# A change to a kernel

A Trainium2 kernel in raw Bass. Each change is traced through the code before it is run; then its result is given, and at the end why.

## The inputs

From the reference program:

~~~python
D_MODEL = 1024
BATCH = 1
SEQ = 512
DEPTH = 1
D_CONV = 1024
CONV_K = 31
D_RNN = 1280
LRU_HEADS = 16
LRU_BLOCK = D_RNN // LRU_HEADS
LRU_CONV_K = 4
LRU_C = 8.0
D_FF = ((int(math.ceil(8 * D_MODEL / 3)) + 255) // 256) * 256
IN_SPLITS = (2 * D_CONV, D_RNN, D_RNN, D_MODEL, D_MODEL)
D_IN = sum(IN_SPLITS)
EPS = 1e-6
D_FF_2 = 2816
N_MOD = 9
GLA_HEADS = 4
GLA_DK = D_MODEL // 2
GLA_DV = D_MODEL
GLA_HK = GLA_DK // GLA_HEADS
GLA_HV = GLA_DV // GLA_HEADS
GLA_RANK = 16
GLA_TAU = 16.0
GLA_CHUNK = 64
FOX_HEADS = 16
FOX_HD = D_MODEL // FOX_HEADS
FOX_W = FOX_HEADS * FOX_HD
Q_BLOCK = 128
SPLITS = (GLA_DK, GLA_DK, GLA_DV, GLA_RANK, GLA_DV, FOX_W, FOX_W, FOX_W, FOX_HEADS, D_MODEL, D_MODEL)
IN_COLS = 2 * GLA_DK + 2 * GLA_DV + GLA_RANK + 3 * FOX_W + FOX_HEADS + 2 * D_MODEL
_drawn_inputs = setup_inputs
def setup_inputs(seed=0):
    out = dict(first_inputs(seed))
    for name, value in second_inputs(seed + 1).items():
        if name != "x":
            out[name + "_2"] = value
    return out
def setup_inputs(seed=0):
    import zlib
    import numpy as np
    out = dict(_drawn_inputs(seed))
    spreads = {}
    factors = {'norm1_g': 4.742,
     'b_in': 2.683,
     'conv_dw_b': 10.443,
     'conv_ln_g': 28.54,
     'conv_ln_b': 29.64,
     'conv_b_out': 20.989,
     'lru_conv_b': 3.307,
     'lru_ba': 29.467,
     'lru_bx': 25.29,
     'norm2_g': 11.569,
     'norm_f_g': 2.668,
     'g_post_2': 3.064,
     'b_a_2': 4.912,
     'b_f_2': 52.408,
     'g_gla_2': 64.879,
     'w_pb_2': 4.3}
    for name, (base, spread) in spreads.items():
        noise = np.random.default_rng([zlib.crc32(name.encode()), seed]).standard_normal(out[name].shape)
        drawn = base * np.exp(spread * noise) if base else spread * noise
        out[name] = __import__('jax').numpy.asarray(drawn.astype(out[name].dtype))
    for name, factor in factors.items():
        out[name] = (out[name] * factor).astype(out[name].dtype)
    return out
~~~

## The kernel

This version passes the check below. Parts that the changes do not touch are left out, as marked.

~~~python
from contextlib import ExitStack
import concourse.bass as bass
from concourse import mybir
F32 = mybir.dt.float32
F32R = mybir.dt.float32r
I32 = mybir.dt.int32
U8 = mybir.dt.uint8
ACT = mybir.ActivationFunctionType
ALU = mybir.AluOpType
AX_X = mybir.AxisListType.X
ds = bass.ds
P = 128
T = 512
D = 1024
KD = D // P
D_RNN = 1280
KR = D_RNN // P
# ... lines 18 to 20 left out
FA, FB = 12, 10
PAD, LPAD = TAPS - 1, LTAPS - 1
EPS = 1e-6
GLA_HEADS, GLA_V = 4, 256
FOX_HEADS, FOX_HD = 16, 64
# ... lines 26 to 31 left out
def make_plan():
# ... lines 33 to 39 left out
    for name, panels, tiles in order:
# ... lines 41 to 44 left out
    p, t, panels, tiles = plan["rv"]
# ... lines 46 to 52 left out
COLS = {}
NCOLS = 0
# ... lines 55 to 59 left out
    COLS[_n] = (NCOLS, _c)
    NCOLS += _c
FILL_A = {n: 8 * i for i, n in enumerate(["h1", "u2", "mix", "hf1", "hf2", "hmix2", "ob", "hf3"])}
FILL_B = {}
# ... lines 64 to 66 left out
    FILL_B[_n] = _b
    _b += _c
NORM = {n: i for i, n in enumerate(["n1", "ln", "n2", "nf", "post1", "pre2", "post2", "pre3", "post3"])}
# ... lines 70 to 79 left out
def build(nc, stream, ada, xT, cols_d, consts_d, masks_d, wa2_d, out, spill_ga, spill_gb, spill_rv):
    ctx = ExitStack()
    with ctx:
# ... lines 83 to 91 left out
        b_hi = sb("b_hi", [P, FA, T], F32R)
        b_lo = sb("b_lo", [P, FA, T], F32R)
        U_ST, X_ST = PAD + T, LPAD + T
        XR0 = (KD + 1) * U_ST
        X0 = XR0 + (KR + 1) * X_ST
        S0 = X0 + KR * T
        G_END = S0 + 9 * T
        G = sb("G", [P, G_END])
        sq = sb("sq", [P, 2, T])
        tmp = sb("tmp", [P, 2, T])
        cols = sb("cols", [P, NCOLS])
        consts = sb("consts", [P, 2, P])
        ones = sb("ones", [P, P])
# ... lines 105 to 109 left out
        lru_c = sb("lru_c", [P, 2, 10])
        lru_t = sb("lru_t", [P, 4, 10])
        ident = consts[:, 0, :]
        tri = consts[:, 1, :]
        def col(name, k):
            at, n = COLS[name]
            return cols[:, at + k:at + k + 1] if isinstance(k, int) else cols[:, ds(k + at, 1)]
        def tiles(at, n):
            return G[:, at:at + n * T].rearrange("p (n t) -> p n t", t=T)
        X = tiles(X0, KD)
        U = G[:, 0:XR0].rearrange("p (n t) -> p n t", t=U_ST)
        XR = G[:, XR0:X0].rearrange("p (n t) -> p n t", t=X_ST)
# ... lines 122 to 128 left out
        Y = tiles(0, KD)
        A5 = [AR[:, 0, :], AR[:, 1, :], G[:, KD * T:(KD + 1) * T], sq[:, 0, :], sq[:, 1, :]]
        ADA = G[:, 0:ADA_SLOTS * D].rearrange("p (n t) -> p n t", t=D)
        ADA_SUM = G[:, KD * T + 2 * D:KD * T + 3 * D]
        SIL = tiles(KD * T + 3 * D, 2)
        QK = tiles(0, 8)
        LA = tiles(8 * T, 4)
        VA = G[:, 12 * T:20 * T].rearrange("p (n t) -> p n t", t=D)
        B0 = X0 + KD * T
        BC, KC, EE, EB, KQ, AD = (G[:, B0 + i * T:B0 + (i + 1) * T] for i in range(6))
# ... lines 139 to 141 left out
        LT = tiles(B0, 5)
        wa2 = G[0:16, B0 + 5 * T:B0 + 6 * T]
        RESET, LOW = sq[:, 0, :], sq[:, 1, :]
        E2 = [KC, EE]
        ONH = G[:, 0:8 * T].rearrange("p (h t e) -> p h t e", h=GLA_HEADS, e=GLA_V)
        R2 = G[:, B0:B0 + 8 * T].rearrange("p (n t) -> p n t", t=D)
        VB = VA
        OB = G[:, 0:8 * T].rearrange("p (n t) -> p n t", t=D)
# ... lines 150 to 158 stand in the diff
        bank += [pair[:, 0:T], pair[:, T:2 * T]]
        ADA_ACC = pair[:, :]
        AUX, BCAST = bank[4], bank[5]
# ... lines 162 to 167 left out
        b_val, b_hi_w, opb = sem("b_val"), sem("b_hi_w"), sem("opb")
        ld_x = [sem(f"ld_x_{i}") for i in range(4)]
        ld_c, ld_m, ld_w2, ld_ga, ld_gb, ld_x2 = (sem(f"ld_{n}") for n in ("c", "m", "w2", "ga", "gb", "x2"))
        vchain = sem("vchain")
        achain = sem("achain")
        const_ready = sem("const_ready")
        sq_ready = sem("sq_ready")
        sq_summed = sem("sq_summed")
        pair_ready = sem("pair_ready")
# ... lines 177 to 190 left out
        lam_e, silc = sem("lam_e"), sem("silc")
# ... lines 192 to 205 left out
        gate2 = sem("gate2")
# ... lines 207 to 211 left out
        class Steps:
            def __init__(self, eng, s):
                self.eng, self.s, self.n, self.i, self.per = eng, s, 0, None, 0
            def next(self, ins):
                self.n += 1
                ins.then_inc(self.s, 1)
                self.eng.wait_ge(self.s, self.n if self.i is None else self.i * self.per + self.n)
# ... lines 219 to 224 left out
            def begin(self, i, per):
                self.i, self.per, self.at = i, per, self.n
            def end(self, turns):
                assert self.n - self.at == self.per, (self.n - self.at, self.per)
                self.n += self.per * (turns - 1)
                self.i = None
        def wait_used(eng, name, i, s):
            eng.wait_ge(used, i * per_turn(name)[0] + (PLAN[name][0] + s + 1 + SRING))
        def wait_evac(eng, name, i, j):
            t = PLAN[name][1] + j
            eng.wait_ge(evac[t % 4], i * per_turn(name)[1] + (t // 4 + 2))
        def bank_of(name, j):
            return bank[(PLAN[name][1] + j) % 4]
        def evac_of(name, j):
            return evac[(PLAN[name][1] + j) % 4]
        block = ctx.enter_context(nc.Block())
        @block.sync
        def _(sp):
            def load(base, i, s):
                p = base + s
                sp.wait_ge(lo_done, i * 8 + (p + 1))
                src = stream[p] if isinstance(i, int) else stream[ds(i * 8 + p, 1)].rearrange("a p c -> p (a c)")
                sp.dma_start(raw[:, p % RING, :], src).then_inc(raw_landed[p % RING], 16)
# ... lines 248 to 273 left out
            for k in range(KD):
                sp.wait_ge(x_ready, X_FINAL + k + 1)
                sp.dma_start(out[:, k, :], X[:, k, :]).then_inc(out_done, 16)
            sp.wait_ge(out_done, 16 * KD)
        @block.gpsimd
        def _(pool):
# ... lines 280 to 291 left out
            def add_pairs(norm):
                for j in range(4):
                    pool.wait_ge(sq_ready, 8 * norm + 2 * j + 2)
                    pool.tensor_tensor(PAIRS[:, j, :], SQ8[:, 2 * j, :], SQ8[:, 2 * j + 1, :], ALU.add)\
                        .then_inc(pair_ready, 1)
            def add_up(norm, k):
                pool.wait_ge(sq_ready, 8 * norm + k + 1)
                if k == 1:
                    pool.tensor_tensor(SQ_ACC, sq[:, 0, :], sq[:, 1, :], ALU.add).then_inc(sq_summed, 2)
                else:
                    pool.wait_ge(sq_summed, 8 * norm + k)
                    pool.tensor_tensor(SQ_ACC, SQ_ACC, sq[:, k % 2, :], ALU.add).then_inc(sq_summed, 1)
            pool.wait_ge(const_ready, 1)
            at = 0
            for norm, stage, K in (("n1", "win", 0), ("n2", "mix", KD), ("post1", "dn2b", FB), ("pre2", "qka", 0),
                                   ("post2", "wout", KD),
                                   ("pre3", "gu3a", 0), ("post3", "dn3b", FB)):
                if K:
                    for k in range(1, KD - 1):
                        to = min(PLAN[stage][0] + ((k + 1) * K - 1) // 4 + 1 + AHEAD, NPANELS)
                        low_run(at, to)
                        add_up(NORM[norm], k)
                        at = to
# ... lines 315 to 321 stand in the diff
                        to = PLAN[stage][0] + 8 * (k + 4)
                        low_run(at, to)
                        at = to
# ... lines 325 to 327 left out
                        pool.tensor_tensor(SQ_ACC, U[:, 0, PAD:U_ST] if k == 1 else SQ_ACC, U[:, k, PAD:U_ST], ALU.add)\
# ... lines 329 to 331 left out
        def _(act):
            own = Steps(act, achain)
            def split(name, i, s):
# ... lines 335 to 340 left out
                act.activation(whi[:, p % SRING, :], raw[:, p % RING, :], ACT.Copy).then_inc(hi_done, 1)
            def tick(name, i, s, n=2):
                for x in range(s, s + n):
                    split(name, i, x + AHEAD)
            def square(norm, k, value):
# ... lines 346 to 353 stand in the diff
                        tick(name, 0, max(k - 4, 0), 1)
                    act.wait_ge(a_val, val + k + 1)
                    if shift is None:
                        act.activation(a_hi[:, k, :], tmp[:, k % 2, :], ACT.Copy).then_inc(a_hi_w, 1)
                    else:
                        act.activation(a_hi[:, k, :], tmp[:, k % 2, :], ACT.Identity, bias=shift(k)).then_inc(a_hi_w, 1)
# ... lines 360 to 369 left out
            def gates_turn(name, i, begun=0):
                for pr in range(2):
# ... lines 372 to 374 left out
                    act.activation(SIL[:, pr, :], bank_of(name, 2 * pr)[:, :], ACT.Silu)\
                       .then_inc(evac_of(name, 2 * pr), 1)
                    wide_tick(name, i, 2 * pr + 1)
                    wait_evac(act, name, i, 2 * pr + 1)
                    act.activation(b_hi[:, ds(i * 2 + pr, 1), :].rearrange("p a t -> p (a t)"), tmp[:, pr, :],
                                   ACT.Copy).then_inc(b_hi_w, 1)
            def ffn_down(name, K, norm, copy):
                for m in range(KD):
                    packed_tick(name, m, K)
                    if copy:
                        wait_used(act, name, 0, ((m + 1) * K - 1) // 4)
                        act.activation(Y[:, m, :], bank_of(name, m)[:, :], ACT.Copy).then_inc(evac_of(name, m), 1)
# ... lines 387 to 389 left out
            def ffn(n, norm):
# ... lines 391 to 393 left out
                ffn_down(f"dn{n}b", FB, norm, False)
            for j in range(4):
                act.dma_start(X[:, 2 * j:2 * j + 2, :], xT[:, 2 * j:2 * j + 2, :]).then_inc(ld_x[j], 16)
            act.dma_start(consts[:, :, :], consts_d).then_inc(ld_c, 16)
            act.dma_start(cols[:, :], cols_d).then_inc(ld_c, 16)
            act.dma_start(G[:, 0:8 * P], masks_d.rearrange("p a b -> p (a b)")).then_inc(ld_m, 16)
            act.wait_ge(const_ready, 1)
# ... lines 401 to 407 stand in the diff
            act.activation(small[:, 7, 0:8], cols[:, COLS["c_2"][0]:COLS["c_2"][0] + 8], ACT.Silu).then_inc(silc, 1)
            for s in range(AHEAD):
                split("win", 0, s)
            round_a("h1", 0, name="win")
# ... lines 412 to 453 left out
            def lru_gates(half, some=range(5)):
                name = f"gates{half}"
                for m in some:
                    if half:
                        act.wait_ge(lru_done, m + 1)
                    for w in range(2):
# ... lines 460 to 465 left out
                        act.activation(R5[:, m, :] if w == 0 else IG[:, n % 2, :], bank_of(name, o)[:, :], ACT.Sigmoid,
                                       bias=col("lru_bx" if w else "lru_ba", n)).then_inc(evac_of(name, o), 1)
            def lru_decay(half):
                for m in range(5):
                    n = 5 * half + m
                    wait_evac(act, f"gates{half}", 0, 2 * m)
                    act.activation(A5[m], R5[:, m, :], ACT.Exp, scale=lru_c[:, 0, n:n + 1]).then_inc(achain, 1)
                    own.n += 1
                    act.wait_ge(achain, own.n)
                    act.activation(R5[:, m, :], R5[:, m, :], ACT.Tanh, scale=lru_c[:, 1, n:n + 1]).then_inc(decay, 1)
# ... lines 476 to 529 left out
            def softplus_step(func, scale, bias):
                for h in range(5):
                    rows = slice(0, P) if h < 4 else slice(32, 48)
                    src = LT[rows, h, :] if func != ACT.Abs else (LA[rows, h, :] if h < 4 else LOW[rows, :])
# ... lines 534 to 614 left out
            def keep_qk(i, j):
                act.activation(QF[:, j % 4, :], bank_of("qkb", j)[:, :], ACT.Copy,
                               scale=FOX_HD ** -0.5 if j % 2 == 0 else 1.0).then_inc(evac_of("qkb", j), 1)
# ... lines 618 to 625 left out
            for m in range(KD):
                act.wait_ge(b_val, m + 1)
                act.activation(b_hi[:, m, :], tmp[:, m % 2, :], ACT.Copy).then_inc(b_hi_w, 1)
            def fox_turn(i, next_qk):
                for u in range(17):
                    if u < 16:
                        n = (u % 4 + 1) * P
                        act.wait_ge(fox_m, i * 16 + (u + 1))
                        act.wait_ge(fox_t, i * 16 + (u + 1))
                        act.activation(PR[:, u % 2, 0:n], bank[6 + u % 2][:, 0:n], ACT.Exp,
                                       bias=small[:, 6, u % 4:u % 4 + 1], accum_out=small[:, 5, u % 4:u % 4 + 1])\
                           .then_inc(fox_p, 1)
                    if u:
                        w = u - 1
                        n = (w % 4 + 1) * P
                        act.wait_ge(fox_t, i * 16 + (w + 3))
                        act.wait_ge(fox_o, i * 16 + (w + 1))
# ... lines 643 to 648 stand in the diff
                    for j in (6, 7):
                        wait_used(act, "qkb", i, 2 * j + 1)
                        keep_qk(i, j)
            with act.Fori(0, FOX_HEADS // 4 - 1) as i:
                fox_turn(i, True)
# ... lines 654 to 674 stand in the diff
                act.activation(Y[:, m, :], bank_of("wout", m)[:, :], ACT.Copy).then_inc(evac_of("wout", m), 1)
                wait_evac(act, "wout", 0, m)
                square(NORM["post2"], m, Y[:, m, :])
            for k in range(KD):
                act.wait_ge(x_ready, 2 * KD + k + 1)
                pair_square(k, X[:, k, :])
            round_a("hf3", 48, lambda k: mods[:, 48 + k:49 + k], "gu3a")
            ffn(3, NORM["post3"])
        @block.tensor
        def _(pe):
            def panel(name, i, s, ks, out_ps, ops, first, last, q0=0, done=True, ready=None):
                p = PLAN[name][0] + s
                pe.wait_ge(lo_done, i * per_turn(name)[0] + (p + 1 + RING))
                hi, lo = ops
                for q, k in enumerate(ks):
                    if ready:
                        pe.wait_ge(ready[0], ready[1] + k + 1)
                    c = slice((q0 + q) * P, (q0 + q + 1) * P)
                    w_hi, w_lo = whi[:, p % SRING, c], wlo[:, p % SRING, c]
                    pe.matmul(out_ps, w_hi, hi[:, k, :], start=first and q == 0, stop=False)
                    pe.matmul(out_ps, w_lo, hi[:, k, :], start=False, stop=False)
                    mm = pe.matmul(out_ps, w_hi, lo[:, k, :], start=False, stop=last and q == len(ks) - 1)
                if done:
                    mm.then_inc(used, 1)
            def bank_free(name, i, j):
                t = PLAN[name][1] + j
                pe.wait_ge(evac[t % 4], i * per_turn(name)[1] + (t // 4 + 1))
            OPA, OPB = (a_hi, a_lo), (b_hi, b_lo)
# ... lines 703 to 708 left out
            def stage8(name, ops, ready, fill, turns):
                with pe.Fori(0, turns) as i:
                    for j in range(4):
                        tile8(name, i, j, ops, ready, fill, j == 0)
# ... lines 713 to 748 left out
            def sum_tile(k, value, done):
                for tt in range(4):
                    mm = pe.matmul(AUX[:, tt:tt + 1], value[:, tt * P:(tt + 1) * P], ones[:, 0:1],
                                   start=(k == 0 and tt == 0), stop=(k == KD - 1 and tt == 3), skip_group_check=True)
                if done is not None:
                    mm.then_inc(done, 1)
            def sum_up(norm):
                pe.wait_ge(sq_summed, 8 * norm + KD - 1)
                sum_tile(0, SQ_ACC, None)
                sum_square(norm, KD - 1)
            def sum_square(norm, k):
                pe.wait_ge(sq_ready, 8 * norm + k + 1)
                sum_tile(k, sq[:, k % 2, :], sq_summed)
            def sum_pairs(n, norm):
# ... lines 763 to 769 stand in the diff
                pe.wait_ge(sq_ready, 8 * NORM["nf"] + k + 1)
                for tt in range(4):
# ... lines 772 to 778 stand in the diff
                for half, K in (("a", FA), ("b", FB)):
                    name = f"gu{n}{half}"
                    turns = K // 2
                    with_ada = 0 if not ada_mods else (6 if half == "a" else 3)
                    if with_ada:
                        m0 = 0 if half == "a" else 6
                        def ada_sum(turns_done):
                            pe.wait_ge(ada_used, turns_done * 8 + (8 * m0 + ADA_SLOTS))
                            for j in range(8):
                                mm = pe.matmul(AUX[:, 8 + j:9 + j], ADA_SUM[:, j * P:(j + 1) * P], ones[:, 0:1],
                                               start=(j == 0), stop=(j == 7), skip_group_check=True)
                            mm.then_inc(ada_psum, 1)
# ... lines 791 to 804 left out
                    for m in range(KD):
                        tile_packed(name, m, K, OPB, opb, FILL_B[f"ffn{n}{half}"])
                        if n == 1 and half == "b" and m:
                            sum_both(m - 1)
                if n == 1:
                    sum_both(KD - 1)
# ... lines 811 to 818 stand in the diff
            def sum_two(s):
                for k in (2 * s, 2 * s + 1):
                    if k < KD:
                        sum_square(NORM["ln"], k)
                if s == 5:
                    broadcast(3)
# ... lines 825 to 834 left out
            def lru_gates(half):
                name = f"gates{half}"
                for o in range(10):
# ... lines 838 to 840 left out
                    pe.wait_ge(opb, FILL_B["xb"] + 5 * half + ks[-1] + 1)
# ... lines 842 to 848 left out
                tile8("convo1", 0, m, OPA, opa, FILL_A["u2"], False)
            for m in range(KD):
                tile_packed("lruo", m, KR, OPB, opb, FILL_B["yb"])
# ... lines 852 to 865 stand in the diff
                pe.wait_ge(lo_done, i * per_turn(name)[0] + (p + 1 + RING))
                for j in range(4):
                    if k == 0:
                        bank_free(name, i, j)
                    c = slice(j * P, (j + 1) * P)
                    out_ps = bank_of(name, j)[:, :]
# ... lines 872 to 874 left out
                    mm = pe.matmul(out_ps, lo[:, k, c], w_hi, start=False, stop=k == KD - 1)
                mm.then_inc(used, 1)
# ... lines 877 to 889 left out
            with pe.Fori(0, GLA_HEADS) as i:
                def wait_in(what):
                    pe.wait_ge(gla_in, i * len(GLA_IN) + (GLA_IN.index(what) + 2))
# ... lines 893 to 898 left out
                def wait_cp(what):
                    pe.wait_ge(gla_cp, i * len(GLA_CP) + (GLA_CP.index(what) + 2))
                def wait_exp(what):
                    pe.wait_ge(gla_exp, i * len(GLA_EXP) + (GLA_EXP.index(what) + 2))
# ... lines 903 to 905 left out
                for c in range(4):
                    cc = slice(c * P, (c + 1) * P)
                    mm = pe.matmul(bank[6][:, cc], KC[:, cc], q_h[:, cc], start=True, stop=True)
                mm.then_inc(gla_mm, 1)
                for l in range(1, 8):
# ... lines 911 to 913 left out
                    for c in range(4):
                        cc = slice(c * P, (c + 1) * P)
                        mm = pe.matmul(bank[6 + l % 2][:, cc], KQ[:, cc], KQ[:, cc], start=True, stop=True)
                    mm.then_inc(gla_mm, 1)
# ... lines 918 to 920 left out
                pe.matmul(bank[6][:, 0:3 * P], KQ[:, 0:P], QX[:, 0:3 * P], start=True, stop=True).then_inc(gla_mm, 1)
# ... lines 922 to 928 left out
                for t in range(4):
                    out_ps = bank[4 + t // 2][:, t % 2 * GLA_V:(t % 2 + 1) * GLA_V]
                    for j in range(t + 1):
                        a = AD[:, t * P:(t + 1) * P] if j == t else AO[:, place[j, t] * P:(place[j, t] + 1) * P]
                        mm = pe.matmul(out_ps, a, VA[:, j, ds(i * GLA_V, GLA_V)], start=j == 0, stop=j == t)
                    if t % 2:
                        mm.then_inc(gla_mm, 1)
# ... lines 936 to 938 left out
            for m in range(KD):
                if m >= 2:
                    pe.wait_ge(b_val, m - 1)
                for t in range(4):
                    mm = pe.transpose(bank[6 + m % 2][:, t * P:(t + 1) * P],
# ... lines 944 to 949 stand in the diff
                    n = (t + 1) * P
                    r = slice(FOX_HD * (h % 2), FOX_HD * (h % 2 + 1))
                    s_ps = bank[6 + u % 2][:, 0:n]
                    pe.wait_ge(fox_p, i * 16 + (u + 1))
                    if t == 0:
                        pe.wait_ge(fox_nf, i * 4 + (h + 1))
                        wait_evac(pe, "qkb", i, h // 2 * 2)
                        wait_evac(pe, "qkb", i, h // 2 * 2 + 1)
                    pe.matmul(s_ps, QF[r, 2 * (h // 2), t * P:(t + 1) * P], QF[r, 2 * (h // 2) + 1, 0:n],
                              start=True, stop=False)
                    pe.matmul(s_ps, ONES_R[32:64, :], NFH[32:64, h % 2, 0:n], start=False, stop=True)\
                      .then_inc(fox_s, 1)
                scores(0)
                scores(1)
                for u in range(16):
                    h, t = u // 4, u % 4
                    pe.wait_ge(fox_p, i * 16 + (u + 3))
                    pe.wait_ge(fox_out, i * 16 + (u + 1))
                    for j in range(t + 1):
                        c = slice(j * P, (j + 1) * P)
                        mm = pe.transpose(bank[4 + u % 2][:, c], PR[:, u % 2, c], ident)
                    mm.then_inc(fox_t, 1)
                    if u < 14:
                        scores(u + 2)
                    if next_qk:
                        j = 4 + u // 4
                        if u % 4 == 0:
                            bank_free("qkb", i, j)
# ... lines 978 to 983 stand in the diff
                                       VB[:, j, ds(i * (4 * FOX_HD) + h * FOX_HD, FOX_HD)],
                                       start=j == 0, stop=j == t)
                    mm.then_inc(fox_o, 1)
            with pe.Fori(0, FOX_HEADS // 4 - 1) as i:
                fox_turn(i, True)
            fox_turn(FOX_HEADS // 4 - 1, False)
            pe.wait_ge(fox_out, 64 + 2)
# ... lines 991 to 1009 stand in the diff
        def _(dve):
            own = Steps(dve, vchain)
            stat = [0]
            filled = {"a": 0, "b": 0}
            def settle():
                for s, n in ((opa, filled["a"]), (opb, filled["b"])):
# ... lines 1016 to 1033 left out
            def norm_stat(norm):
                dve.wait_ge(sq_summed, 8 * (norm + 1))
                rsqrt(AUX[:, 0:4], 4, 1.0 / D)
                diagonal(small[:, 1, :])
                dve.wait_ge(bc_ready, stat[0])
# ... lines 1039 to 1046 left out
            def operand_a(fill, scale, shift=None):
                for k in range(KD + 1):
                    if k < KD:
                        if k > 1:
                            dve.wait_ge(opa, FILL_A[fill] + k - 1)
                        dve.scalar_tensor_tensor(out=tmp[:, k % 2, :], in0=X[:, k, :], scalar=scale(k), in1=BCAST[:, :],
                                                 op0=ALU.mult, op1=ALU.mult).then_inc(a_val, 1)
                    if k:
                        lo_a(fill, k - 1, shift)
                filled["a"] = FILL_A[fill] + KD
# ... lines 1057 to 1067 left out
            def gate_pair(name, i, pr, at):
                wait_evac(dve, name, i, 2 * pr)
                wait_used(dve, name, i, 5 + 2 * pr)
                dve.wait_ge(opb, i * 2 + (at + pr - 1))
                dve.tensor_tensor(tmp[:, pr, :], SIL[:, pr, :], bank_of(name, 2 * pr + 1)[:, :], ALU.mult)\
                   .then_inc(evac_of(name, 2 * pr + 1), 1)
                dve.wait_ge(b_hi_w, i * 2 + (at + pr + 1))
                dve.tensor_tensor(b_lo[:, ds(i * 2 + pr, 1), :].rearrange("p a t -> p (a t)"), tmp[:, pr, :],
                                  b_hi[:, ds(i * 2 + pr, 1), :].rearrange("p a t -> p (a t)").bitcast(F32),
                                  ALU.subtract).then_inc(opb, 1)
# ... lines 1078 to 1087 left out
            def ffn(n, with_ada):
                for half, K in (("a", FA), ("b", FB)):
# ... lines 1090 to 1122 left out
                    for m in range(KD):
                        if n > 1 and half == "a":
                            break
                        acc = X if n == 1 else Y
# ... lines 1127 to 1129 left out
                        dve.tensor_tensor(acc[:, m, :], acc[:, m, :], bank_of(name, m)[:, :], ALU.add)\
                           .then_inc(evac_of(name, m), 1)
            dve.memset(ones[:, :], 1.0).then_inc(vchain, 1)
# ... lines 1133 to 1138 left out
                dve.memset(small[:, 4, 0:1], 0.0).then_inc(s, 1)
                dve.wait_ge(s, 1)
            dve.memset(small[:, 5, 0:1], 0.0).then_inc(const_ready, 1)
# ... lines 1142 to 1149 stand in the diff
            dve.wait_ge(ld_m, 16)
# ... lines 1151 to 1173 stand in the diff
                for k in range(lo, hi):
                    src = U[:, ds(m + 1, 1), k:k + T].rearrange("p a t -> p (a t)")
                    wk = cols[:, ds(m + (COLS["conv_dw_w"][0] + 8 * k), 1)]
                    acc = odd if k % 2 else even
                    if k == 0:
                        ins = dve.tensor_scalar(acc, src, wk, cols[:, ds(m + COLS["conv_dw_b"][0], 1)],
                                                ALU.mult, ALU.add)
                    elif k == 1:
# ... lines 1182 to 1186 left out
                    if k == TAPS - 1:
                        own.all()
                        dve.tensor_tensor(dst, even, tmp[:, 0, :], ALU.add).then_inc(conv_done, 1)
                        dve.wait_ge(conv_done, m + 1)
            with dve.Fori(0, 2) as i:
                own.begin(i, TAPS)
                for pr in range(4):
                    j = pr % 2
                    dve.wait_ge(evac[2 * j + 1], i * 2 + (pr // 2 + 2))
                    dve.scalar_tensor_tensor(
                        out=U[:, ds(i * 4 + (pr + 1), 1), PAD:U_ST].rearrange("p a t -> p (a t)"), in0=bank[2 * j][:, :],
                        scalar=cols[:, ds(i * 8 + (COLS["b_in"][0] + 2 * pr), 1)], in1=R5[:, j, :],
                        op0=ALU.add, op1=ALU.mult).then_inc(evac[2 * j], 1)
# ... lines 1200 to 1205 stand in the diff
                own.end(KD - 2)
            def lru_conv(m):
                wait_evac(dve, "win", 0, 16 + m)
                dst, acc = XR[:, m, LPAD:X_ST], bank[6 + m % 2][:, :]
                for k in range(LTAPS):
                    src = XR[:, m + 1, k:k + T]
                    if k == 0:
                        ins = dve.tensor_scalar(acc, src, col("lru_conv_w", m), col("lru_conv_b", m), ALU.mult, ALU.add)
# ... lines 1214 to 1218 left out
                dve.tensor_copy(b_hi[:, m, :], dst).then_inc(b_hi_w, 1)
                dve.wait_ge(b_hi_w, m + 1)
                dve.tensor_tensor(b_lo[:, m, :], dst, b_hi[:, m, :].bitcast(F32), ALU.subtract).then_inc(opb, 1)
# ... lines 1222 to 1229 left out
            for k in range(KD):
                dve.tensor_tensor(U[:, k, PAD:U_ST], U[:, k, PAD:U_ST], BCAST[:, :], ALU.subtract).then_inc(centred, 1)
# ... lines 1232 to 1240 left out
            def lru_variance(half):
                for m in range(5):
# ... lines 1243 to 1246 left out
                    dve.scalar_tensor_tensor(out=R5[:, m, :], in0=tmp[:, 0, :], scalar=1.0, in1=R5[:, m, :],
                                             op0=ALU.add, op1=ALU.mult).then_inc(var_ready, 1)
            def lru_scan(half, m):
# ... lines 1250 to 1255 left out
                dve.tensor_tensor(RG[:, n, :], tmp[:, 1, :], RG[:, n, :], ALU.mult).then_inc(lru_done, 1)
                dve.wait_ge(lru_done, n + 1)
                dve.tensor_copy(b_hi[:, n, :], RG[:, n, :]).then_inc(b_hi_w, 1)
                dve.wait_ge(b_hi_w, KR + n + 1)
                dve.tensor_tensor(b_lo[:, n, :], RG[:, n, :], b_hi[:, n, :].bitcast(F32), ALU.subtract)\
                   .then_inc(opb, 1)
            def conv_out(half, m):
# ... lines 1263 to 1266 left out
                dve.scalar_tensor_tensor(out=g, in0=bank_of(f"convo{half}", m)[:, :], scalar=col("conv_b_out", 4 * half + m),
                                         in1=g, op0=ALU.add, op1=ALU.mult).then_inc(evac_of(f"convo{half}", m), 1)
            norm_stat(NORM["ln"])
            for k in range(KD + 1):
                if k < KD:
                    if k > 1:
                        dve.wait_ge(opa, FILL_A["u2"] + k - 1)
                    dve.scalar_tensor_tensor(out=tmp[:, k % 2, :], in0=U[:, k, PAD:U_ST], scalar=col("conv_ln_g", k),
                                             in1=BCAST[:, :], op0=ALU.mult, op1=ALU.mult).then_inc(a_val, 1)
# ... lines 1276 to 1458 left out
            for m in range(KD + 1):
                if m < KD:
                    dve.wait_ge(oa_t, m + 1)
                    if m >= 2:
                        dve.wait_ge(opb, FILL_B["oa"] + m - 1)
                    dve.tensor_scalar(tmp[:, m % 2, :], bank[6 + m % 2][:, :], col("g_gla_2", m), None, ALU.mult)\
                       .then_inc(b_val, 1)
                if m:
# ... lines 1467 to 1474 stand in the diff
                    dve.tensor_scalar(NFH[32:64, h % 2, :], FHL[32:64, :].bitcast(F32),
                                      small[32:64, 7, ds(i * 4 + h, 1)], None, ALU.mult).then_inc(fox_nf, 1)
                def maximum(u):
                    t = u % 4
                    s_ps = bank[6 + u % 2]
                    dve.wait_ge(fox_s, i * 16 + (u + 1))
                    own.next(dve.tensor_tensor(s_ps[:, t * P:(t + 1) * P], s_ps[:, t * P:(t + 1) * P], tri, ALU.add))
# ... lines 1482 to 1488 stand in the diff
                for u in range(16):
                    h, t = u // 4, u % 4
# ... lines 1491 to 1494 left out
                    dve.wait_ge(fox_o, i * 16 + (u + 3))
                    own.next(dve.reciprocal(small[:, 1, u % 2:u % 2 + 1], small[:, 5, t:t + 1]))
# ... lines 1497 to 1521 stand in the diff
                    dve.tensor_tensor(b_lo[:, m - 1, :], tmp[:, (m - 1) % 2, :], b_hi[:, m - 1, :].bitcast(F32),
                                      ALU.subtract).then_inc(opb, 1)
            filled["a"], filled["b"] = FILL_A["ob"] + KD, FILL_B["merged"] + KD
            norm_stat(NORM["post2"])
            residual(1)
            norm_stat(NORM["pre3"])
# ... lines 1528 to 1565 left out
def kernel(**inputs):
# ... lines 1567 to 1582 left out
    w2 = v["w_in_2"][0]
# ... lines 1584 to 1610 left out
    cols = np.concatenate(columns, 1)
# ... lines 1612 to 1625 left out
    args.append(nc.dram_tensor("spill_rv", (P, 4 * KD, T), F32, kind="Internal").ap())
# ... lines 1627 to 1630 left out
~~~

## The check

Each version is built for the chip and then run in the instruction-level simulator with its race detector on. The run must end, and the outputs must be finite and agree with the reference within bounds. A version can fail by a data race, a semaphore race, a deadlock, NaN or inf, wrong values, a read of memory that it has not written, or a refusal by the build. The simulator fills memory that was never written with NaN and refuses most reads of bytes that still belong to an earlier tile.

## Change 1, to the kernel above

~~~diff
--- before.py
+++ after.py
@@ -150,9 +150,13 @@
         QF = tiles(8 * T, 4)
         PR, PT = tiles(B0, 2), tiles(B0 + 2 * T, 2)
         FHL, FLO, NFH, ONES_R = b_lo[:, 9, :], b_lo[32:48, 10, :], b_hi[:, 8:10, :], b_lo[:, 8, 0:P]
-        GA2, GB2 = tiles(12 * T, KD), tiles(B0, KD)
+        GA2, PA7 = tiles(12 * T, KD), tiles(B0 + 4 * T, 7)
+        def gb2(m):
+            return QF[:, m, :] if m < 4 else tiles(B0, 4)[:, m - 4, :]
+        def pa_out(m):
+            return PA7[:, m, :] if m < 7 else sq[:, 0, :]
         assert B0 + 11 * T <= G_END and 20 * T <= X0
-        SQ8, PAIRS = tiles(8 * T, KD), tiles(16 * T, 4)
+        SQ8, PAIRS, SQ_FIRST = tiles(8 * T, KD), tiles(16 * T, 4), tiles(S0, KD)
         SQ_ACC = tmp[:, 1, :]
         bank = [ctx.enter_context(nc.psum_tensor(f"bank{i}", [P, T], F32)) for i in range(6)]
         pair = ctx.enter_context(nc.psum_tensor("bank6", [P, 2 * T], F32))
@@ -315,7 +319,8 @@
                 else:
                     to = PLAN[stage][0] + (AHEAD if at else 0)
                     low_run(at, to)
-                    add_pairs(NORM[norm])
+                    if norm != "n1":
+                        add_pairs(NORM[norm])
                     at = to
                 if stage == "win":
                     for k in range(1, KD - 1):
@@ -346,8 +351,8 @@
                 if 8 * norm + k - 1 > 0:
                     act.wait_ge(sq_summed, 8 * norm + k - 1)
                 act.activation(sq[:, k % 2, :], value, ACT.Square).then_inc(sq_ready, 1)
-            def pair_square(k, value):
-                act.activation(SQ8[:, k, :], value, ACT.Square).then_inc(sq_ready, 1)
+            def pair_square(k, value, where=SQ8):
+                act.activation(where[:, k, :], value, ACT.Square).then_inc(sq_ready, 1)
             def round_a(fill, val, shift=None, name=None):
                 for k in range(KD):
                     if k in (0, 5, 6, 7):
@@ -401,7 +406,7 @@
             for k in range(KD):
                 if k % 2 == 0:
                     act.wait_ge(ld_x[k // 2], 16)
-                pair_square(k, X[:, k, :])
+                pair_square(k, X[:, k, :], SQ_FIRST)
             act.wait_ge(ld_c, 32)
             own.next(act.activation(lru_t[:, 0, :], cols[:, COLS["lru_lambda"][0]:COLS["lru_lambda"][0] + KR], ACT.Abs))
             act.activation(lru_t[:, 1, :], lru_t[:, 0, :], ACT.Exp, scale=-1.0).then_inc(lam_e, 1)
@@ -643,6 +648,8 @@
                         act.activation(PT[:, w % 2, 0:n], bank[4 + w % 2][:, 0:n], ACT.Copy).then_inc(fox_pt, 1)
                     if next_qk and u < 16 and u % 2 == 0:
                         tick("qkb", i, 8 + u // 2, 1)
+                    if not next_qk and u < 16 and u % 4 < 3:
+                        tick("pa", 0, 3 * (u // 4) + u % 4, 1)
                     if next_qk and u in (9, 11):
                         keep_qk(i, 4 + u // 10)
                 if next_qk:
@@ -654,21 +661,23 @@
             fox_turn(FOX_HEADS // 4 - 1, False)
             act.wait_ge(fox_o, 4 * FOX_HEADS + 2)
             act.dma_start(GA2[:, :, :], spill_rv[:, 2 * KD:3 * KD, :]).then_inc(ld_ga, 16)
-            act.dma_start(GB2[:, :, :], spill_rv[:, 3 * KD:4 * KD, :]).then_inc(ld_gb, 16)
+            act.dma_start(QF[:, :, :], spill_rv[:, 3 * KD:3 * KD + 4, :]).then_inc(ld_gb, 16)
+            act.dma_start(tiles(B0, 4), spill_rv[:, 3 * KD + 4:4 * KD, :]).then_inc(ld_gb, 16)
             for m in range(KD):
                 act.wait_ge(ob_t, m + 1)
                 act.activation(a_hi[:, m, :], bank[6 + m % 2][:, :], ACT.Copy).then_inc(a_hi_w, 1)
+                if m % 2:
+                    tick("pa", 0, 12 + m // 2, 1)
             act.wait_ge(ld_ga, 32)
-            for m in range(KD):
-                tick("pa", 0, 2 * m)
-                act.activation(GA2[:, m, :], GA2[:, m, :], ACT.Sigmoid).then_inc(gate2, 1)
-            act.wait_ge(ld_gb, 32)
-            for m in range(KD):
-                act.activation(GB2[:, m, :], GB2[:, m, :], ACT.Sigmoid).then_inc(gate2, 1)
-            for m in range(KD):
-                tick("pb", 0, 2 * m)
-                act.wait_ge(b_val, KD + m + 1)
-                act.activation(b_hi[:, m, :], tmp[:, m % 2, :], ACT.Copy).then_inc(b_hi_w, 1)
+            act.wait_ge(ld_gb, 48)
+            for m in range(KD + 1):
+                if m < KD:
+                    act.activation(GA2[:, m, :], GA2[:, m, :], ACT.Sigmoid).then_inc(gate2, 1)
+                    act.activation(gb2(m), gb2(m), ACT.Sigmoid).then_inc(gate2, 1)
+                    tick("pb", 0, 2 * m)
+                if m:
+                    act.wait_ge(b_val, KD + m)
+                    act.activation(b_hi[:, m - 1, :], tmp[:, (m - 1) % 2, :], ACT.Copy).then_inc(b_hi_w, 1)
             for m in range(KD):
                 tick("wout", 0, 2 * m)
                 wait_used(act, "wout", 0, 2 * m + 1)
@@ -763,7 +772,7 @@
                 for j in range(4):
                     pe.wait_ge(pair_ready, 4 * n + j + 1)
                     for tt in range(4):
-                        mm = pe.matmul(AUX[:, tt:tt + 1], PAIRS[:, j, tt * P:(tt + 1) * P], ones[:, 0:1],
+                        mm = pe.matmul(AUX[:, tt:tt + 1], (SQ_FIRST[:, 2 * j] if n == 0 else PAIRS[:, j])[:, tt * P:(tt + 1) * P], ones[:, 0:1],
                                        start=(j == 0 and tt == 0), stop=(j == 3 and tt == 3), skip_group_check=True)
                     mm.then_inc(sq_summed, 2)
             def sum_both(k):
@@ -772,7 +781,11 @@
                     mm = pe.matmul(AUX[:, 2 * tt:2 * tt + 2], sq[:, k % 2, tt * P:(tt + 1) * P], one_g2[:, k, :],
                                    start=(k == 0 and tt == 0), stop=(k == KD - 1 and tt == 3), skip_group_check=True)
                 mm.then_inc(sq_summed, 1)
-            def broadcast(n, src=tmp[:, 0, :], dst=BCAST):
+            def keep_warm(n):
+                for _ in range(n):
+                    pe.matmul(bank[7][:, 0:P], ones[:, :], ones[:, :], start=True, stop=True)
+            def broadcast(n, src=tmp[:, 0, :], dst=BCAST, warm=0):
+                keep_warm(warm)
                 pe.wait_ge(st_ready, n)
                 pe.matmul(dst[:, :], ones[:, :], src, start=True, stop=True).then_inc(bc_ready, 1)
             def ffn(n, norm, ada_mods, fill):
@@ -811,8 +824,10 @@
                 else:
                     sum_up(norm)
             pe.wait_ge(const_ready, 1)
+            keep_warm(14)
             sum_pairs(0, "n1")
-            broadcast(1)
+            broadcast(1, warm=12)
+            keep_warm(12)
             wide_stage("win", OPA, opa, FILL_A["h1"], 9)
             def win_turn(i, halves=(0, 1), beside=None):
                 wide_turn("win", i, OPA, opa, FILL_A["h1"], halves, beside)
@@ -852,14 +867,18 @@
             for m in range(KD):
                 tile8("mix", 0, m, OPA, opa, FILL_A["mix"], m == 0)
             sum_up(NORM["n2"])
-            broadcast(4)
+            broadcast(4, warm=12)
+            keep_warm(12)
             ffn(1, NORM["nf"], True, FILL_A["hf1"])
-            broadcast(5)
+            broadcast(5, warm=22)
             broadcast(6, src=sq[:, 0, :], dst=bank[6])
+            keep_warm(6)
             ffn(2, NORM["post1"], False, FILL_A["hf2"])
-            broadcast(7)
+            broadcast(7, warm=12)
+            keep_warm(26)
             sum_pairs(1, "pre2")
-            broadcast(8)
+            broadcast(8, warm=12)
+            keep_warm(12)
             def row_panel(name, i, k, ops):
                 hi, lo = ops
                 p = PLAN[name][0] + k
@@ -944,6 +963,11 @@
                                       ONH[:, m // 2, t, m % 2 * P:(m % 2 + 1) * P], ident)
                 mm.then_inc(oa_t, 1)
             pe.wait_ge(ld_v, 32)
+            def pa_panel(p):
+                if p % 2 == 0:
+                    bank_free("pa", 0, p // 2)
+                h = p % 2
+                panel("pa", 0, p, range(4 * h, 4 * h + 4), bank_of("pa", p // 2)[:, :], OPB, h == 0, h == 1)
             def fox_turn(i, next_qk):
                 def scores(u):
                     h, t = u // 4, u % 4
@@ -978,6 +1002,10 @@
                         k = 2 * (u % 4)
                         panel("qkb", i, 8 + u // 2, (k, k + 1), bank_of("qkb", j)[:, :], OPA, u % 4 == 0, u % 4 == 3,
                               q0=k % 4, done=u % 2 == 1)
+                    elif u % 4 < 3:
+                        if u == 0:
+                            pe.wait_ge(opb, FILL_B["oa"] + KD)
+                        pa_panel(3 * (u // 4) + u % 4)
                     pe.wait_ge(fox_pt, i * 16 + (u + 3))
                     for j in range(t + 1):
                         mm = pe.matmul(bank[4 + u % 2][:, 0:FOX_HD], PT[:, u % 2, j * P:(j + 1) * P],
@@ -991,19 +1019,20 @@
             for m in range(KD):
                 if m >= 2:
                     pe.wait_ge(opa, FILL_A["ob"] + m - 1)
-                else:
-                    pe.wait_ge(opb, FILL_B["oa"] + KD)
                 for t in range(4):
                     mm = pe.transpose(bank[6 + m % 2][:, t * P:(t + 1) * P], OB[:, t, m * P:(m + 1) * P], ident)
                 mm.then_inc(ob_t, 1)
-            stage8("pa", OPB, opb, FILL_B["oa"], 2)
+                if m % 2:
+                    pa_panel(12 + m // 2)
             stage8("pb", OPA, opa, FILL_A["ob"], 2)
             for m in range(KD):
                 tile8("wout", 0, m, OPB, opb, FILL_B["merged"], m == 0)
             sum_up(NORM["post2"])
-            broadcast(9)
+            broadcast(9, warm=12)
+            keep_warm(26)
             sum_pairs(2, "pre3")
-            broadcast(10)
+            broadcast(10, warm=12)
+            keep_warm(12)
             ffn(3, NORM["post3"], False, FILL_A["hf3"])
             broadcast(11)
         @block.vector
@@ -1142,8 +1171,9 @@
             dve.wait_ge(ld_c, 32)
             for s in ld_x:
                 dve.wait_ge(s, 16)
-            norm_stat(NORM["n1"])
-            operand_a("h1", lambda k: col("norm1_g", k))
+            for j in range(4):
+                dve.wait_ge(sq_ready, 2 * j + 2)
+                dve.tensor_tensor(SQ_FIRST[:, 2 * j, :], SQ_FIRST[:, 2 * j, :], SQ_FIRST[:, 2 * j + 1, :], ALU.add).then_inc(pair_ready, 1)
             own.next(dve.memset(one_g2[:, :, 0:1], 1.0))
             g = cols[:, COLS["norm_f_g"][0]:COLS["norm_f_g"][0] + KD]
             own.next(dve.tensor_tensor(one_g2[:, :, 1], g, g, ALU.mult))
@@ -1151,23 +1181,8 @@
             own.next(dve.tensor_copy(masks[:, :, :].rearrange("p a b -> p (a b)"), G[:, 0:8 * P]))
             own.next(dve.memset(U[:, :, 0:PAD], 0.0))
             own.next(dve.memset(XR[:, :, 0:LPAD], 0.0))
-            dve.wait_ge(lam_e, 1)
-            w, w2, acc = (lru_t[:, r, :] for r in (0, 2, 3))
-            e = lru_t[:, 1, :]
-            own.next(dve.tensor_scalar(w2, e, 2.0, None, ALU.add))
-            own.next(dve.reciprocal(acc, w2))
-            own.next(dve.tensor_tensor(w, e, acc, ALU.mult))
-            own.next(dve.tensor_tensor(w2, w, w, ALU.mult))
-            own.next(dve.tensor_scalar(acc, w2, 1.0 / 17, 1.0 / 15, ALU.mult, ALU.add))
-            for n in (13, 11, 9, 7, 5, 3, 1):
-                own.next(dve.tensor_tensor(acc, acc, w2, ALU.mult))
-                own.next(dve.tensor_scalar(acc, acc, 1.0 / n, None, ALU.add))
-            own.next(dve.scalar_tensor_tensor(out=acc, in0=acc, scalar=2.0, in1=w, op0=ALU.mult, op1=ALU.mult))
-            lam = cols[:, COLS["lru_lambda"][0]:COLS["lru_lambda"][0] + KR]
-            own.next(dve.tensor_scalar(w, lam, -1.0, 0.0, ALU.mult, ALU.max))
-            own.next(dve.tensor_tensor(w, w, acc, ALU.add))
-            own.next(dve.tensor_scalar(lru_c[:, 0, :], w, -8.0, None, ALU.mult))
-            own.next(dve.tensor_scalar(lru_c[:, 1, :], w, 8.0, None, ALU.mult))
+            norm_stat(NORM["n1"])
+            operand_a("h1", lambda k: col("norm1_g", k))
             def conv_taps(m, lo, hi):
                 dst = U[:, ds(m, 1), PAD:U_ST].rearrange("p a t -> p (a t)")
                 even, odd = bank[6][:, :], bank[7][:, :]
@@ -1200,6 +1215,23 @@
                     dve.wait_ge(evac[2 * j], i * 2 + (pr // 2 + 2))
                     conv_taps(i, 8 * pr, min(8 * pr + 8, TAPS))
                 own.end(2)
+            dve.wait_ge(lam_e, 1)
+            w, w2, acc = (lru_t[:, r, :] for r in (0, 2, 3))
+            e = lru_t[:, 1, :]
+            own.next(dve.tensor_scalar(w2, e, 2.0, None, ALU.add))
+            own.next(dve.reciprocal(acc, w2))
+            own.next(dve.tensor_tensor(w, e, acc, ALU.mult))
+            own.next(dve.tensor_tensor(w2, w, w, ALU.mult))
+            own.next(dve.tensor_scalar(acc, w2, 1.0 / 17, 1.0 / 15, ALU.mult, ALU.add))
+            for n in (13, 11, 9, 7, 5, 3, 1):
+                own.next(dve.tensor_tensor(acc, acc, w2, ALU.mult))
+                own.next(dve.tensor_scalar(acc, acc, 1.0 / n, None, ALU.add))
+            own.next(dve.scalar_tensor_tensor(out=acc, in0=acc, scalar=2.0, in1=w, op0=ALU.mult, op1=ALU.mult))
+            lam = cols[:, COLS["lru_lambda"][0]:COLS["lru_lambda"][0] + KR]
+            own.next(dve.tensor_scalar(w, lam, -1.0, 0.0, ALU.mult, ALU.max))
+            own.next(dve.tensor_tensor(w, w, acc, ALU.add))
+            own.next(dve.tensor_scalar(lru_c[:, 0, :], w, -8.0, None, ALU.mult))
+            own.next(dve.tensor_scalar(lru_c[:, 1, :], w, 8.0, None, ALU.mult))
             with dve.Fori(2, KD) as i:
                 own.begin(i - 2, TAPS)
                 conv_taps(i, 0, TAPS)
@@ -1467,8 +1499,11 @@
                     dve.wait_ge(b_hi_w, FILL_B["oa"] + m)
                     dve.tensor_tensor(b_lo[:, m - 1, :], tmp[:, (m - 1) % 2, :], b_hi[:, m - 1, :].bitcast(F32),
                                       ALU.subtract).then_inc(opb, 1)
+            def keep_pa(m):
+                wait_used(dve, "pa", 0, 2 * m + 1)
+                dve.tensor_copy(pa_out(m), bank_of("pa", m)[:, :]).then_inc(evac_of("pa", m), 1)
             dve.wait_ge(ld_f, 16)
-            with dve.Fori(0, FOX_HEADS // 4) as i:
+            def fox_turn(i, with_pa):
                 def forget_sums(h):
                     if h >= 2:
                         dve.wait_ge(fox_s, i * 16 + 4 * (h - 1))
@@ -1482,7 +1517,6 @@
                     own.next(dve.tensor_reduce(small[:, 0, u % 2:u % 2 + 1], s_ps[:, 0:(t + 1) * P], AX_X, ALU.max))
                     dve.tensor_scalar(small[:, 6, t:t + 1], small[:, 0, u % 2:u % 2 + 1], -1.0, None, ALU.mult)\
                        .then_inc(fox_m, 1)
-                own.begin(i, 16 * 3)
                 forget_sums(0)
                 maximum(0)
                 maximum(1)
@@ -1497,25 +1531,30 @@
                     dve.tensor_scalar(OB[:, t, ds(i * (4 * FOX_HD) + h * FOX_HD, FOX_HD)],
                                       bank[4 + u % 2][:, 0:FOX_HD], small[:, 1, u % 2:u % 2 + 1], None, ALU.mult)\
                        .then_inc(fox_out, 1)
-                own.end(FOX_HEADS // 4)
+                    if with_pa and u in (1, 4, 6, 9, 12, 14):
+                        keep_pa((1, 4, 6, 9, 12, 14).index(u))
+            with dve.Fori(0, FOX_HEADS // 4 - 1) as i:
+                own.begin(i, 16 * 3)
+                fox_turn(i, False)
+                own.end(FOX_HEADS // 4 - 1)
+            fox_turn(FOX_HEADS // 4 - 1, True)
             for m in range(KD):
                 dve.wait_ge(a_hi_w, FILL_A["ob"] + m + 1)
                 dve.tensor_tensor(a_lo[:, m, :], bank[6 + m % 2][:, :], a_hi[:, m, :].bitcast(F32), ALU.subtract)\
                    .then_inc(opa, 1)
-            for m in range(KD):
-                wait_used(dve, "pa", 0, 2 * m + 1)
-                dve.wait_ge(gate2, m + 1)
-                dve.tensor_tensor(GA2[:, m, :], bank_of("pa", m)[:, :], GA2[:, m, :], ALU.mult)\
-                   .then_inc(evac_of("pa", m), 1)
+                if m == 4:
+                    keep_pa(6)
+            keep_pa(7)
             for m in range(KD + 1):
                 if m < KD:
+                    dve.wait_ge(gate2, 2 * m + 2)
+                    wait_evac(dve, "pa", 0, m)
+                    own.next(dve.tensor_tensor(GA2[:, m, :], pa_out(m), GA2[:, m, :], ALU.mult))
                     wait_used(dve, "pb", 0, 2 * m + 1)
-                    dve.wait_ge(gate2, KD + m + 1)
                     dve.wait_ge(opb, FILL_B["merged"] + m - 1)
-                    dve.tensor_tensor(tmp[:, m % 2, :], bank_of("pb", m)[:, :], GB2[:, m, :], ALU.mult)\
+                    dve.tensor_tensor(tmp[:, m % 2, :], bank_of("pb", m)[:, :], gb2(m), ALU.mult)\
                        .then_inc(evac_of("pb", m), 1)
                     wait_evac(dve, "pb", 0, m)
-                    wait_evac(dve, "pa", 0, m)
                     dve.tensor_tensor(tmp[:, m % 2, :], tmp[:, m % 2, :], GA2[:, m, :], ALU.add).then_inc(b_val, 1)
                 if m:
                     dve.wait_ge(b_hi_w, FILL_B["merged"] + m)
~~~

### Trace

**Step 1. The hunks, in order.**
- Aliases: `GB2` goes. `PA7` is seven tiles from B0+4T. `gb2(m)` is QF for m<4, else B0+(m-4)T. `pa_out(7)` is `sq[:,0]`. `SQ_FIRST` is eight tiles from S0.
- Pool: `add_pairs` is skipped for n1.
- ACT: `pair_square` gets a destination. "pa" ticks move into the last fox turn and the ob loop. The gate loads are split, and the gate loop is fused with the merged `b_hi` writes.
- PE: n1 sums read `SQ_FIRST`. `keep_warm` writes bank 7, columns 0:128. "pa" panels move into fox and ob.
- DVE: pair sums for n1, setup moved before `norm_stat`, and the lru constants moved between the conv loops. `fox_turn` becomes 3 loop trips plus one static, with `keep_pa`. The merge is reordered.

**Step 2. Does `SQ_FIRST` fit, and is it free?** It spans S0 to S0+8T and `G_END` is S0+9T. X covers X0..X0+8T, and S0 is X0+10T. The mask load fills G[0:1024], and the U/XR pads end below X0. ACT writes the squares. DVE waits `sq_ready` 2j+2, adds in place into tile 2j and increments `pair_ready`. PE waits j+1 and reads tile 2j. The pads no longer meet the squares, which used to sit at 8T, so the memsets may precede `norm_stat`. The masks copy, through `own.next`, completes before the U pad memset.

**Step 3. `pair_ready` and `sq_summed` counts.** DVE gives 4. Pool's pre2 gives 5..8, matching `4 * n + j + 1` with n=1. Pool's pre2 increments wait for `sq_ready` counts far downstream of PE's first wait, so the two incrementers do not mix. `sq_summed` still gains 2×4=8, which `norm_stat` expects.

**Step 4. The lru constants.** `lam_e` is still waited. `own.end(2)` has closed the first loop (`self.i=None`), so `own.next` waits plain n, and the following `begin(i - 2, TAPS)` starts from the enlarged n. Is `lru_c` ready for ACT in `lru_decay`? The gate matmuls wait `opb` for "xb", written by `lru_conv` on DVE. If those calls follow the second conv loop, as the definition does, they come after these chained writes. ACT then waits on the gates. The call lines are left out, but nothing printed puts the read earlier.

**Step 5. `keep_warm` and bank 7 at the start.** `ones` is covered by `const_ready`. The first DVE use of bank 7 is `conv_taps`, behind `evac[2 * j + 1]`, which follows later PE panels. The Trainium skill's TensorE page says matmuls complete in program order, so the warm ones are done.

**Step 6. `keep_warm(12)` before `ffn(1, ...)`.** `ADA_ACC` is banks 6 and 7. Could an engine write it while the warm matmuls run? PE issues them after `broadcast(4)`, whose `bc_ready` releases DVE. DVE then runs `operand_a` for hf1, whose low parts need ACT's `a_hi_w`. In `round_a`, ACT runs ticks at k=5,6,7, splitting panels 1+AHEAD to 3+AHEAD. A split must have its SRING slot freed by `used`; if 3+AHEAD reaches SRING, that is a gu1a panel, issued after the warm matmuls, and a_hi[7] then orders DVE after them. SRING, AHEAD and the ada lines are left out, so this stays open: no failure is shown.

**Step 7. Other warm sites.** Before broadcast 4, bank 7's conv users precede the mix operand on DVE. Before broadcast 5, `ada_sum` has waited for `ada_used`. Broadcast 6 targets bank 6, and the six following warm matmuls touch bank 7 only, a separate bank from the one DVE reads. At broadcasts 9 and 10, the ob readers are behind the `opa` waits of "pb".

**Step 8. "pa" panels in the last fox turn.** With u%4<3, p=3(u//4)+u%4: u=0,1,2 give 0,1,2; u=4 gives 3; u=14 gives 11. The second panels of tiles 0..5 fall at u=1,4,6,9,12,14, exactly the `keep_pa` list. DVE reaches `keep_pa` after waiting `fox_o` for u, which PE raises after the panel. Tile 4 (p=8, u=10) needs tile 0's eviction, done at u=1. Tile 5 (p=10, u=13) needs tile 1's, done at u=4. Panels 12..15 come at ob m=1,3,5,7. Tile 6 ends at m=3 and DVE takes it at m=4; PE's m=4 and m=5 need only `opa` m-1, already given. Tile 7 is taken last. No cycle appears.

**Step 9. ACT's ticks.** Twelve in fox (s=0..11) plus 12..15 in ob make the former 16. At u, ACT copies PT for u-1 before its tick, so PE can finish u-1. PE's panel needs a split made AHEAD panels earlier. OPB rows 0..7 hold "oa". Fox scratch uses rows 8..10, so they do not meet.

**Step 10. Destinations.** PR and PT take B0..B0+4T, and PA7 takes B0+4T..B0+11T = S0+9T = `G_END`. `sq[:,0]` is next written by ACT's post2 square, behind "wout" `used`, hence behind the merge read. The gate loads start after `fox_o` 66, when PE has finished QF, PR, PT and VB. `ld_gb` was waited at 32 after one load, so two loads reach 48.

**Step 11. The merge.** `gate2` rises twice per m, and DVE waits 2m+2: 2 at m=0, 10 at m=4, 16 at m=7. Each product into GA2 is waited by `own.next`, and the tmp product by `wait_evac` of "pb". ACT writes `b_hi[m-1]` after `b_val` KD+m; that count follows "pb" `used`, so all "pa" reads of `b_hi` are over. Does the fused loop lock? At m=4 ACT gives both gates and ticks before waiting b_val KD+4, produced by DVE's m=3, whose gates are already given. It advances.

**Step 12. DVE's split fox loop.** `own.end(3)` adds 48×2. The static turn has i=3 as an integer and waits plain n. 3×16 plus 16 steps matches PE's `fox_out` 64+2.

**Step 13. Weighing.** Counts, spans and waits close wherever printed. The riskiest new access is the warm matmul into bank 7 before `ADA_ACC` is used. The likely closing line is the `tick(name, 0, max(k - 4, 0), 1)` in `round_a`, with its unseen slot wait. The forecast is a pass, with a data race as the remaining danger.

Verdict before the run: it passes the check (chance of passing: 73 in 100).

### Result

The version passed the check. It also gave the right result on a Trainium2 chip.

## Why change 1 passed

A near version failed with a data race:

~~~text
RaceCondition: Single-core race (core 0)
WRITE(G) without proper synchronization with prior op READ(G) which is PE instruction #17, but this WRITE is only synchronized with PE instructions through #0.
Prior Instruction I-4346 :  PE Matmult out=[dt.float32@bank4_set+2:[[512, 128], [1, 1]]] in=[dt.float32@ones_set:[[128, 128], [1, 1]], dt.float32@G_set+8448:[[20271, 128], [1, 128]]] start_tensor_calc=False stop_tensor_calc=False tile_size=(128, 128) tile_position=(0, 0) 
Current Instruction I-12118 : DVE Memset wait:S[vchain]>=5 out=[dt.float32@G_set+4878:[[20271, 128], [515, 11], [1, 3]]] mode=Const constant=0  update:S[vchain]++1
~~~

From that version to this one:

~~~diff
--- before.py
+++ after.py
@@ -157,5 +157,5 @@
             return PA7[:, m, :] if m < 7 else sq[:, 0, :]
         assert B0 + 11 * T <= G_END and 20 * T <= X0
-        SQ8, PAIRS = tiles(8 * T, KD), tiles(16 * T, 4)
+        SQ8, PAIRS, SQ_FIRST = tiles(8 * T, KD), tiles(16 * T, 4), tiles(S0, KD)
         SQ_ACC = tmp[:, 1, :]
         bank = [ctx.enter_context(nc.psum_tensor(f"bank{i}", [P, T], F32)) for i in range(6)]
@@ -352,6 +352,6 @@
                     act.wait_ge(sq_summed, 8 * norm + k - 1)
                 act.activation(sq[:, k % 2, :], value, ACT.Square).then_inc(sq_ready, 1)
-            def pair_square(k, value):
-                act.activation(SQ8[:, k, :], value, ACT.Square).then_inc(sq_ready, 1)
+            def pair_square(k, value, where=SQ8):
+                act.activation(where[:, k, :], value, ACT.Square).then_inc(sq_ready, 1)
             def round_a(fill, val, shift=None, name=None):
                 for k in range(KD):
@@ -407,5 +407,5 @@
                 if k % 2 == 0:
                     act.wait_ge(ld_x[k // 2], 16)
-                pair_square(k, X[:, k, :])
+                pair_square(k, X[:, k, :], SQ_FIRST)
             act.wait_ge(ld_c, 32)
             own.next(act.activation(lru_t[:, 0, :], cols[:, COLS["lru_lambda"][0]:COLS["lru_lambda"][0] + KR], ACT.Abs))
@@ -773,5 +773,5 @@
                     pe.wait_ge(pair_ready, 4 * n + j + 1)
                     for tt in range(4):
-                        mm = pe.matmul(AUX[:, tt:tt + 1], PAIRS[:, j, tt * P:(tt + 1) * P], ones[:, 0:1],
+                        mm = pe.matmul(AUX[:, tt:tt + 1], (SQ_FIRST[:, 2 * j] if n == 0 else PAIRS[:, j])[:, tt * P:(tt + 1) * P], ones[:, 0:1],
                                        start=(j == 0 and tt == 0), stop=(j == 3 and tt == 3), skip_group_check=True)
                     mm.then_inc(sq_summed, 2)
@@ -1174,5 +1174,5 @@
             for j in range(4):
                 dve.wait_ge(sq_ready, 2 * j + 2)
-                dve.tensor_tensor(PAIRS[:, j, :], SQ8[:, 2 * j, :], SQ8[:, 2 * j + 1, :], ALU.add).then_inc(pair_ready, 1)
+                dve.tensor_tensor(SQ_FIRST[:, 2 * j, :], SQ_FIRST[:, 2 * j, :], SQ_FIRST[:, 2 * j + 1, :], ALU.add).then_inc(pair_ready, 1)
             own.next(dve.memset(one_g2[:, :, 0:1], 1.0))
             g = cols[:, COLS["norm_f_g"][0]:COLS["norm_f_g"][0] + KD]
~~~

In the printed diff the riskiest move puts the pad memsets ahead of `norm_stat(NORM["n1"])`. In the earlier passing kernel that call's `dve.wait_ge(sq_summed, 8 * (norm + 1))` came first, so PE had finished reading the pair sums before DVE cleared any pad.

The near version had moved the memsets but kept the sums in `PAIRS`. Its message names a PE read at `G_set+8448`. `PAIRS` starts at 16·512 = 8192, so this is pair 0, columns 256 to 383. The DVE memset starts at 4878 with step 515. Its eighth run starts at 4878 + 7·515 = 8483, inside 8448..8575. DVE waited only on `vchain`, and nothing ordered it behind PE.

This version places the sums in `SQ_FIRST, ... tiles(S0, KD)`. S0 = 15663, and the eight tiles end at 19759, below `G_END` = 20271. U and XR end at X0 = 10543, so neither memset can touch a square or a sum. ACT writes there, DVE adds there and PE reads `SQ_FIRST[:, 2 * j]`. `norm_stat` still waits for `sq_summed` to reach 8, from four increments of 2, before `operand_a`.

The rule is that a write must be ordered behind another engine's read of the same bytes. It comes from the message, and the overview skill page also calls unsynced concurrent access a real hazard.

The trace in hindsight. Step 2 decided it: it placed the squares at S0, beyond the pads. It mentions only "the squares, which used to sit at 8T"; the pair named by the near run involved `PAIRS` at 16T, which the step never names.

Step 6 left the bank 7 warm site before `ffn(1, ...)` open, and step 13 ranked that site as riskiest on an unseen slot wait. The pass shows that the simulator found no race there; the ordering line stays unprinted. Step 4 rests on left-out call lines, and step 7 on left-out ADA lines. Step 7 also passes over the warm matmuls around broadcasts 7 and 8.

To carry over. When memsets move ahead of a wait on another engine's reads, compute the element range of every alias in the shared buffer, strided pads and intermediate sums included, and check that each overlap still has a wait.
